# A change to a kernel

A Trainium2 kernel in raw Bass. Each change is traced through the code before it is run; then its result is given, and at the end why.

## The inputs

From the reference program:

~~~python
D_MODEL = 1024
BATCH = 1
SEQ = 512
DEPTH = 1
GRID_W = 64
CTX_LEN = 256
EPS = 1e-6
N_MOD = 6
SSD_EXPAND = 2
D_SSD = SSD_EXPAND * D_MODEL
SSD_HEADDIM = 64
SSD_HEADS = D_SSD // SSD_HEADDIM
SSD_GROUPS = 4
SSD_HPG = SSD_HEADS // SSD_GROUPS
SSD_STATE = 128
SSD_CONV = 3
SSD_CHUNK = 128
D_BC = SSD_GROUPS * SSD_STATE
D_XBC = D_SSD + 2 * D_BC
DT_MIN = 1e-3
DT_MAX = 1e-1
ATT_HEADS = 16
ATT_KV_HEADS = 4
ATT_GROUP = ATT_HEADS // ATT_KV_HEADS
ATT_HEADDIM = 64
WINDOW = 128
ATT_BLOCK = 128
D_Q = ATT_HEADS * ATT_HEADDIM
D_KV = ATT_KV_HEADS * ATT_HEADDIM
ROPE_BASE = 10000.0
D_FF = 2816
FFN_CONV = 3
N_BRANCH = 2
Z0 = 0
XBC0 = Z0 + D_SSD
DT0 = XBC0 + D_XBC
Q0 = DT0 + 2 * SSD_HEADS
K0 = Q0 + D_Q
V0 = K0 + D_KV
G0 = V0 + D_KV
D_IN = G0 + N_BRANCH * D_MODEL
CHUNK = 64
MEM_LEN = 256
NEG = -1e30
FOX_HEAD_DIM = 64
D_FOX = 3 * D_MODEL // 4
FOX_HEADS = D_FOX // FOX_HEAD_DIM
Q_BLOCK = 128
D_S5 = 3 * D_MODEL // 4
S5_GROUP = 16
S5_GROUPS = D_S5 // S5_GROUP
def setup_inputs(seed=0):
    out = dict(first_inputs(seed))
    for name, value in second_inputs(seed + 1).items():
        if name != "x":
            out[name + "_2"] = value
    return out
def setup_inputs(seed=0):
    import zlib
    import numpy as np
    out = dict(_drawn_inputs(seed))
    spreads = {}
    factors = {'ctx': 3.76,
     'b_mod': 5.101,
     'norm1_g': 4.253,
     'norm2_g': 3.496,
     'ssd_conv_b': 8.0,
     'ssd_d': 51.156,
     'ssd_norm_g': 6.457,
     'att_sink': 8.0,
     'ffn_conv_b': 8.0,
     'g_norm_2': 8.0,
     'g_mem_norm_2': 8.0,
     'g_final_2': 8.349,
     'b_merge_2': 41.701,
     'lam_re_2': 64.0,
     'lam_im_2': 64.0,
     'log_step_2': 62.712,
     's5_b_re_2': 64.0,
     's5_b_im_2': 64.0,
     's5_c_re_2': 64.0,
     's5_c_im_2': 64.0,
     'b_glu_2': 64.0}
    for name, (base, spread) in spreads.items():
        noise = np.random.default_rng([zlib.crc32(name.encode()), seed]).standard_normal(out[name].shape)
        drawn = base * np.exp(spread * noise) if base else spread * noise
        out[name] = __import__('jax').numpy.asarray(drawn.astype(out[name].dtype))
    for name, factor in factors.items():
        out[name] = (out[name] * factor).astype(out[name].dtype)
    return out
~~~

## The kernel

This version passes the check below. Parts that the changes do not touch are left out, as marked.

~~~python
from contextlib import ExitStack
import numpy as np
import concourse.bass as bass
from concourse import mybir
ALU = mybir.AluOpType
ACT = mybir.ActivationFunctionType
F32 = mybir.dt.float32
F32R = mybir.dt.float32r
BF16 = mybir.dt.bfloat16
AXX = mybir.AxisListType.X
P = 128
EPS = 1e-6
# ... lines 13 to 15 left out
AHEAD = 2
# ... lines 17 to 36 left out
    def wait_ge(self, points):
        for name, v in points:
            if self.seen.get(name, 0) < v:
                self.seen[name] = v
                self.e.wait_ge(self.sems[name], v)
# ... lines 42 to 44 left out
    def __init__(self, table, sems, sem, name, engine=None, by=1):
        sems[name] = sem
        self.table, self.sem, self.name, self.engine, self.by, self.n = table, sem, name, engine, by, 0
    def mark(self, *events):
        self.n += self.by
        if self.engine is not None:
            self.engine.recent = (self.name, self.n)
        for k in events:
            self.table.points.setdefault(k, []).append((self.name, self.n))
        return self.sem, self.by
# ... lines 55 to 63 left out
        before, self.users[k] = self.users[k], use
# ... lines 65 to 77 left out
    at, done, out = [0] * len(tasks), [0.0] * len(tasks), []
# ... lines 79 to 217 left out
    last = [(SHARE["gf"], [("gf", 5)]), (0.0, [("gfout", 5)])]
# ... lines 219 to 329 left out
    first, rest = window_steps()
# ... lines 331 to 385 left out
QUARTERS = {"a11b11": (0, 0), "a12b21": (4, 0), "s4b22": (4, 256)}
# ... lines 387 to 430 left out
    if g is None or s in DUO:
# ... lines 432 to 434 left out
class Plan:
    def __init__(self):
        self.order = order()
        self.blocks, self.first, self.upto, self.pair, self.loads = [], {}, [], [], []
# ... lines 439 to 477 left out
        first = [self.first[s] for s in self.order[a:b] if s in self.first]
        lo, hi = min(first) + AHEAD, max(first) + AHEAD + 1
        own = {self.first[s] for s in (("mk", 2), ("mk", 3), ("mv", 1, 0), ("mv", 1, 1), ("o2", 1), ("o2", 3), ("o2", 5), ("o2", 7)) if s in self.first}
        self.low = ["dve" if lo <= p < hi or p in own else "pool" for p in range(len(self.blocks))]
def program(nc, A, out, plan, before):
    ctx = ExitStack()
    with ctx:
        table, sems = Table(), {}
        def signal(name, engine=None, by=1):
            return Signal(table, sems, ctx.enter_context(nc.semaphore(name)), name, engine, by)
        def at(*event):
            return before.points[event] if before else []
# ... lines 490 to 496 left out
        PE, ACTE, DVE, POOL, SP = (Engine(e, sems, n) for e, n in (
            (nc.tensor, "PE"), (nc.scalar, "ACT"), (nc.vector, "DVE"), (nc.gpsimd, "POOL"), (nc.sync, "SP")))
        FOUR = (PE, ACTE, DVE, POOL)
        gemm_done, mod_done, sums_done, turned = (signal(n, PE) for n in ("gemm_done", "mod_done", "sums_done", "turned"))
        ssd_done, scores_done, mixed, s5_done = (signal(n, PE) for n in ("ssd_done", "scores_done", "mixed", "s5_done"))
        w_high, x_high, a_moved, a_func, a_step = (signal(n, ACTE) for n in ("w_high", "x_high", "a_moved", "a_func", "a_step"))
        v_wlow, v_xlow, v_moved, v_made, v_step = (signal(n, DVE) for n in ("v_wlow", "v_xlow", "v_moved", "v_made", "v_step"))
# ... lines 504 to 522 left out
        def small(name, shape, dt=F32):
            n = int(np.prod(shape[1:])) * (2 if dt == BF16 else 4)
            o = cursor[0]
            cursor[0] += (n + 31) // 32 * 32
            assert cursor[0] <= 50 * 1024
            return nc.alloc_sbuf_tensor_at(name, shape, dt, offset=384 + o)
        ps = ctx.enter_context(nc.psum_tensor("ps", [P, 8, 512], F32))
# ... lines 530 to 537 left out
        nst = small("nst", [P, 9, 8])
        power = small("power", [P, 1])
        tmp16 = small("tmp16", [P, 16])
        sink3, sinkt, pick3 = sbuf("sink3", [P, 16], 223.25, BF16), sbuf("sinkt", [P, 2, 16], 223.28125, BF16), sbuf("pick3", [P, 1], 223.34375, BF16)
        modS = small("modS", [P, 48, 2])
        A1 = small("A1", [P, 8, 2])
        A2 = small("A2", [P, 8])
        pk_ = small("pk_", [P, 17, 24])
# ... lines 546 to 592 left out
        sml = sbuf("small", [P, 8, 4], 214.25)
# ... lines 594 to 637 left out
        dd5 = small("dd5", [P, 6, 16])
# ... lines 639 to 650 left out
        as_time = lambda x: x.rearrange("p (j t) -> p j t", t=8)
        quads = lambda x: x.rearrange("p (i j) -> p i j", j=64)
        X2 = sbuf("X2", [P, 4, 1024], 134)
        T_h = [sbuf(f"T{n}h", [P, 4, 256], kb, F32R)[:, :, :] for n, kb in enumerate((134, 142, 50))] + [H_h[:, 0:4, 256:512]]
        T_l = [sbuf(f"T{n}l", [P, 4, 256], kb, F32R)[:, :, :] for n, kb in enumerate((138, 146, 198))] + [H_l[:, 0:4, 256:512]]
        tq = sbuf("tq", [P, 3, 4, 256], 162)
        part = sbuf("part", [P, 4, 256], 218)
        xrow = sbuf("xrow", [P, 4, 512], 134)
# ... lines 659 to 665 stand in the diff
            "hT": (lambda k: hT_h[:, k, :], lambda k: hT_l[:, k, :]),
            "qp": (lambda k: qp_h[:, k, :], lambda k: qp_l[:, k, :]),
            "yp": (lambda k: yp_h[:, k, :], lambda k: yp_l[:, k, :]),
            "mp": (lambda k: mp[:, k, :], lambda k: mp[:, 8 + k, :]),
            "h2": (lambda k: h2_h[:, k, :], lambda k: h2_l[:, k, :]),
            "pr": (lambda k: pr_h[:, k, :], lambda k: pr_l[:, k, :]),
            "hm": (lambda k: hm_h[:, k, :], lambda k: hm_l[:, k, :]),
            "hn": (lambda k: hn_h[:, k, :], lambda k: hn_l[:, k, :]),
# ... lines 674 to 689 left out
        def bank(use, ring, wide=1):
            if ring == OLDEST:
                b = min((0, 1, 3, 4, 5, 6, 7), key=lambda j: given[j])
            else:
                i = turn.get(ring, 0)
                turn[ring] = i + 1
                b = ring[i % len(ring)]
            for j in range(b, b + wide):
                given[j] = max(given) + 1
            for j in range(b, b + wide):
                if bank_user[j] is not None:
                    PE.wait_ge(at("out of", bank_user[j]))
                bank_user[j] = use
            table.slots["bank", use] = b
            return b
        def mod_piece(j, n):
            i = 4 * j + n
# ... lines 707 to 712 stand in the diff
        def heads(x):
            return x.rearrange("p (r q) -> p r q", q=64)
        def scaled(i):
            return xw[:, i, :] if i < 2 else xwc[:, i - 2, :]
        def head_scale(x):
            return x.unsqueeze(2).to_broadcast([P, 8, 64])
        flat = lambda x: x.rearrange("p a b -> p (a b)")
# ... lines 720 to 725 left out
        def window(i):
            n = i % 4
            lo, hi = max(n - 1, 0), min(n + 1, 3)
            nw = hi - lo + 1
            return n, i // 4, lo, hi, nw, 512 - nw * 128, nw * 128 + 257
# ... lines 731 to 744 left out
        def fence(engine, name):
            told = {"PE": [turned, ssd_done, sums_done] if name == "ssd" else [], "ACT": [x_high, a_moved, a_func, a_step], "DVE": [v_xlow, v_moved, v_made, v_step], "POOL": [p_xlow, p_made, p_step]}
            table.points["at fence", name, engine.name] = sum((x.so_far() for x in told[engine.name]), []) or engine.here()
# ... lines 748 to 750 left out
        def tensor_program():
# ... lines 752 to 759 left out
            def gemm(s):
                w, m, kt, x, cols = gemm_of(s)
                hi, lo = PAIR[x]
                banks = [bank((s, t0), ring_of_gemms[0]) for t0, _ in cols]
                for n, k0 in enumerate(range(0, kt, 8)):
# ... lines 765 to 768 left out
                    for (t0, t1), b in zip(cols, banks):
                        o = ps[:, b, 0:t1 - t0]
                        for k in range(k0, k0 + kk):
                            c = slice((k - k0) * 128, (k - k0 + 1) * 128)
                            PE.wait_ge(at("pair", x, k))
                            e.matmul(o, whi[:, i, c], hi(k)[:, t0:t1], start=(k == 0), stop=False)
                            e.matmul(o, whi[:, i, c], lo(k)[:, t0:t1], start=False, stop=False)
                            if s in FRESH:
                                PE.wait_ge(at("split", p))
                                last = e.matmul(o, wlo[:, i, c], hi(k)[:, t0:t1], start=False, stop=(k == kt - 1))
                        for k in range(k0, k0 + kk) if s not in FRESH else ():
                            c = slice((k - k0) * 128, (k - k0 + 1) * 128)
                            if k in (k0, k0 + 4):
                                PE.wait_ge(at("first half" if k == k0 else "split", p))
                            last = e.matmul(o, wlo[:, i, c], hi(k)[:, t0:t1], start=False, stop=(k == kt - 1))
                        events = [("gemm", s, t0)] * (k0 + 8 >= kt) + [("used", p)] * (t0 == cols[-1][0])
                        last.then_inc(*gemm_done.mark(*events))
            def seven(s):
# ... lines 787 to 789 left out
                todo = ((("a11b11", 0), ("a22t4", 512)), (("a12b21", 0),), (("s1t1", 0), ("s2t2", 512)), (("s3t3", 0), ("s4b22", 512)))[part_of]
                PE.wait_ge(at("high", p))
                for group in [todo] if part_of >= 2 else [(x,) for x in todo]:
                    for name, c0 in group:
# ... lines 794 to 796 left out
                        hi, lo = (PAIR["H"][n] if name in QUARTERS else None for n in (0, 1))
                        for k in range(4):
                            if name in QUARTERS:
                                k0, t0 = QUARTERS[name]
                                xh, xl = hi(k0 + k)[:, t0:t0 + 256], lo(k0 + k)[:, t0:t0 + 256]
# ... lines 802 to 806 left out
                    for name, c0 in group:
# ... lines 808 to 816 left out
                        events = [("used", p)] * (name == todo[-1][0]) + [("gemm", ("gl", q, 2 * j + 1), 0)] * (name == "s4b22")
                        last.then_inc(*gemm_done.mark(("product", name, q, j), *events))
            def narrow(s, M, x, cols):
                p = plan.first[s]
                i = plan.pair[p] % PAIRS
                hi, lo = PAIR[x]
                PE.wait_ge(at("split", p))
                for t0, t1 in cols:
                    o = ps[0:M, bank((s, t0), ring_of_gemms[0]), 0:t1 - t0]
                    for k in range(8):
                        c = slice(k * M, (k + 1) * M)
                        PE.wait_ge(at("pair", x, k))
                        e.matmul(o, whi[:, i, c], hi(k)[:, t0:t1], start=(k == 0), stop=False)
                        e.matmul(o, whi[:, i, c], lo(k)[:, t0:t1], start=False, stop=False)
                        last = e.matmul(o, wlo[:, i, c], hi(k)[:, t0:t1], start=False, stop=(k == 7))
                    last.then_inc(*gemm_done.mark(("gemm", s, t0), *[("used", p)] * (t1 == cols[-1][1])))
            def add_up(n, j, names):
                b = bank(("stat", n), {"in": (5,), "mem": ring_of_gemms[0]}.get(n, (7,))) if j == 0 else bank_of(("stat", n))
                for i, name in enumerate(names):
                    buf, T, KT, ring = NORM[name]
                    x = buf[:, slot(ring.name, (name, j)), :]
                    PE.wait_ge(at("square", name, j))
# ... lines 839 to 841 left out
                    last.then_inc(*sums_done.mark(("free", ring.name, (name, j)), *[("sum", n)] * (j == KT - 1 and i == len(names) - 1)))
            def spread(use, row, T, ring, ready):
# ... lines 844 to 846 left out
                for t in range(T // 128):
                    last = e.transpose(o[:, t * 128:(t + 1) * 128], nst[:, row, t:t + 1].to_broadcast([P, 128]), ident)
                last.then_inc(*sums_done.mark(("spread",) + use))
            def token_major(s):
# ... lines 851 to 853 left out
                hi, lo = PAIR[x]
# ... lines 855 to 857 left out
                t = slice(c * 128, (c + 1) * 128)
                for k in range(8):
                    i = plan.pair[p + k // 4] % PAIRS
                    w = slice((k % 4) * 256, (k % 4 + 1) * 256)
# ... lines 862 to 864 left out
                    e.matmul(o, hi(k)[:, t], whi[:, i, w], start=(k == 0), stop=False)
                    e.matmul(o, lo(k)[:, t], whi[:, i, w], start=False, stop=False)
                for k in range(8):
                    i = plan.pair[p + k // 4] % PAIRS
                    w = slice((k % 4) * 256, (k % 4 + 1) * 256)
                    if k % 4 == 0:
                        PE.wait_ge(at("split", p + k // 4))
                    last = e.matmul(o, hi(k)[:, t], wlo[:, i, w], start=False, stop=(k == 7))
                last.then_inc(*gemm_done.mark(("gemm", s), *[("used", p), ("used", p + 1)] * (c == last_c)))
            for s in plan.order:
# ... lines 875 to 877 left out
                elif k == "total" and s[1] == "in":
                    b = bank(("stat", s[1]), (5,))
                    PE.wait_ge(at("squares", s[1]))
                    for t in range(6):
                        last = e.matmul(ps[:, b, t:t + 1], acc1[:, t * 128:(t + 1) * 128], ones[:, 0:1], start=True, stop=True)
                    last.then_inc(*sums_done.mark(("sum", s[1])))
                elif k == "total":
# ... lines 885 to 887 left out
                    PE.wait_ge(at("squares", n))
                    for i, (name, x) in enumerate(zip(parts_of(n), accs)):
                        y = None if n != "x1" else sq4[:, slot("sq4", (name, 7)), :]
                        if y is not None:
                            PE.wait_ge(at("square", name, 7))
                        for t in range(nb):
                            o, c = i * nb + t, slice(t * 128, (t + 1) * 128)
# ... lines 895 to 897 left out
                    last.then_inc(*sums_done.mark(("sum", n), *[("free", "sq4", (name, 7)) for name in parts_of(n) if n == "x1"]))
                elif k == "duo":
                    two, q = s[1:3], s[3]
                    hi, lo = PAIR[gemm_of(two[0])[3]]
# ... lines 902 to 907 left out
                    for x in two:
                        p = plan.first[x]
                        i, b = plan.pair[p] % PAIRS, bank_of((x, 0))
                        c = slice(q * 128, (q + 1) * 128)
                        e.matmul(ps[:, b, :], whi[:, i, c], hi(q), start=(q == 0), stop=False)
                        e.matmul(ps[:, b, :], whi[:, i, c], lo(q), start=False, stop=False)
                    for x in two:
# ... lines 915 to 918 left out
                        for r in {0: (), 1: (), 2: (0, 1, 2)}.get(q, (q,)):
                            c = slice(r * 128, (r + 1) * 128)
                            last = e.matmul(ps[:, b, :], wlo[:, i, c], hi(r), start=False, stop=(r == 7))
# ... lines 922 to 932 left out
                elif k in ("o2", "o2t"):
                    hi, lo = PAIR["mp2"]
                    if k == "o2":
                        q = s[1]
                        p = plan.first["o2", q]
                        wh, wl = home(p)
                        todo = [(2 * c + h, slice(c * 128, c * 128 + 128), slice(h * 512, h * 512 + 512)) for c in (0, 1) for h in (0, 1)]
                        PE.wait_ge(at("high", p))
                        PE.wait_ge(at("pair", "mp2", q))
                        for b, t, w in todo:
                            if q == 0:
                                bank(("o2", b // 2, b % 2), (b,))
                            e.matmul(ps[:, b, :], hi(q)[:, t], wh[:, w], start=(q == 0), stop=False)
                            e.matmul(ps[:, b, :], lo(q)[:, t], wh[:, w], start=False, stop=False)
                        PE.wait_ge(at("split", p))
                        for b, t, w in todo:
                            last = e.matmul(ps[:, b, :], hi(q)[:, t], wl[:, w], start=False, stop=(q == 7))
                            if q == 7:
                                last.then_inc(*gemm_done.mark(("o2", b // 2, b % 2)))
                        todo = []
# ... lines 953 to 969 stand in the diff
                    _, n, half = s
                    hi, lo = PAIR["hn"]
                    PE.wait_ge(at("memory again"))
                    p = plan.first[s]
                    i = plan.pair[p] % PAIRS
                    PE.wait_ge(at("high", p))
                    for c in (0, 1):
                        use = ("tm", "w_mv", n, c)
                        o = ps[:, bank(use, ring_of_gemms[0]) if half == 0 else bank_of(use), 0:256]
                        t = slice(c * 128, (c + 1) * 128)
                        for q in range(4):
                            k, w = 4 * half + q, slice(q * 256, (q + 1) * 256)
                            e.matmul(o, hi(k)[:, t], whi[:, i, w], start=(k == 0), stop=False)
                            e.matmul(o, lo(k)[:, t], whi[:, i, w], start=False, stop=False)
                    PE.wait_ge(at("split", p))
                    for c in (0, 1):
                        use = ("tm", "w_mv", n, c)
                        o = ps[:, bank_of(use), 0:256]
                        t = slice(c * 128, (c + 1) * 128)
                        for q in range(4):
                            k, w = 4 * half + q, slice(q * 256, (q + 1) * 256)
                            last = e.matmul(o, hi(k)[:, t], wlo[:, i, w], start=False, stop=(k == 7))
# ... lines 992 to 1022 left out
                elif k == "dtx":
# ... lines 1024 to 1032 left out
                    hi, lo = PAIR["hT"]
                    q = s[1]
                    PE.wait_ge(at("pair", "hT", q))
                    c = slice(q * 128, (q + 1) * 128)
                    for (t0, t1), b in zip(ALL, banks[2:]):
                        o = ps[:, b, 0:t1 - t0]
                        e.matmul(o, whi[:, wx, c], hi(q)[:, t0:t1], start=(q == 0), stop=False)
                        e.matmul(o, whi[:, wx, c], lo(q)[:, t0:t1], start=False, stop=False)
                        last = e.matmul(o, wlo[:, wx, c], hi(q)[:, t0:t1], start=False, stop=(q == 7))
                        if q == 7:
                            last.then_inc(*gemm_done.mark(("gemm", x, t0), *[("used", px)] * (t1 == LT)))
                    for (t0, t1), b in zip(ALL, banks[:2]):
                        if q:
                            e.matmul(ps[0:64, b, 0:t1 - t0], whi[:, wd, q * 128:q * 128 + 64], lo(q)[:, t0:t1], start=False, stop=False)
                        last = e.matmul(ps[:, b, 0:t1 - t0], whi[:, wd, q * 128:q * 128 + 128], hi(q)[:, t0:t1], start=(q == 0), stop=(q == 7))
                        if q == 0:
                            e.matmul(ps[0:64, b, 0:t1 - t0], whi[:, wd, 0:64], lo(0)[:, t0:t1], start=False, stop=False)
# ... lines 1050 to 1122 left out
                elif k == "ysum":
                    b = bank(("stat", "y"), ring_of_gemms[0])
                    PE.wait_ge(at("squares", "y"))
                    for t in range(4):
                        last = e.matmul(ps[:, b, t:t + 1], acc[:, t * 128:(t + 1) * 128], ones[:, 0:1], start=True, stop=True)
                    last.then_inc(*sums_done.mark(("sum", "y")))
# ... lines 1129 to 1154 left out
                elif k == "score":
                    _, i, j = s
                    n, kv, lo, hi, nw, w0, Wd = window(i)
# ... lines 1158 to 1182 left out
                elif k == "pv":
                    i = s[1]
                    n, kv, lo, hi, nw, w0, Wd = window(i)
# ... lines 1186 to 1242 left out
                elif k == "fscore":
# ... lines 1244 to 1246 left out
                    if n != 1:
# ... lines 1248 to 1250 left out
                        PE.wait_ge(at("forget row", h))
# ... lines 1252 to 1305 left out
        def scalar_program():
# ... lines 1307 to 1321 left out
            def square(n, k, x, scale=1.0):
                buf, T, _, ring = NORM[n]
                if k == 0 and buf is sq4:
                    before_it = {"x2": "x1", "x2f": "x1", }.get(n)
                    if before_it:
                        ACTE.wait_ge(at("sum", before_it))
# ... lines 1328 to 1330 left out
                e.activation(dst, x, ACT.Square, scale=scale).then_inc(*a_func.mark(("square", n, k)))
# ... lines 1332 to 1343 left out
            def exp_row(dst, S, sm, event, ready, *drained):
                ACTE.wait_ge(ready)
                e.activation(dst, S, ACT.Exp, bias=sm[:, 1:2], accum_out=sm[:, 2:3]).then_inc(*a_func.mark(event, *drained))
# ... lines 1347 to 1349 left out
            for t, s in enumerate(plan.order):
# ... lines 1351 to 1366 left out
                elif k == "h1":
                    j = s[1]
                    ACTE.wait_ge(at("by root", 6) + at("a1", 6) if j == 6 else at("h", j))
# ... lines 1370 to 1378 left out
                elif k == "dt":
# ... lines 1380 to 1384 left out
                    elif s[1] == 1:
                        ACTE.wait_ge(at("row constants"))
# ... lines 1387 to 1477 left out
                elif k == "zsum":
# ... lines 1479 to 1481 left out
                    e.activation(sq[:, i, :], yg[:, j, :], ACT.Square).then_inc(*a_func.mark(("y squared", m)))
# ... lines 1483 to 1535 left out
                elif k == "score":
                    _, i, j = s
                    n, kv, lo, hi, nw, w0, Wd = window(i)
# ... lines 1539 to 1650 left out
                elif k == "s5gelu":
# ... lines 1652 to 1655 left out
                    e.activation(sq[:, i, :], y, ACT.Square).then_inc(*a_func.mark(("y5 squared", m)))
# ... lines 1657 to 1780 left out
                            ACTE.wait_ge(at("pair", "ym2", j))
                    high_part("mp2", m, sq[:, m % 2, :], *at("joined", m))
                elif k == "xturn":
                    _, half, c = s
                    ACTE.wait_ge(at("x turned by rows", half, c))
                    if half:
                        ACTE.wait_ge(at("x row kept", 0, c))
# ... lines 1788 to 1800 stand in the diff
                    e.activation(X2[:, c, 0:512], X2[:, c, 0:512], ACT.Copy, scale=nst[:, 3, c:c + 1]).then_inc(*a_step.mark(("result", c, 0)))
        raw_ring = Ring(table, "raw", [0, 1])
        rt_ring = Ring(table, "rt", [0, 1])
        ua_ring = Ring(table, "ua", [0, 1, 2, 3])
        ub_ring = Ring(table, "ub", [0, 1])
        z5_ring = Ring(table, "z5", [0, 1])
        gr_ring = Ring(table, "gr", [2, 3, 4, 5, 6, 7, 0, 1])
# ... lines 1808 to 1813 stand in the diff
                    low[0] += 1
                    if plan.pair[p] is None or plan.low[p] != "dve":
                        continue
                    n, (h, l) = plan.blocks[p][1], home(p)
                    DVE.wait_ge(at("high", p))
                    e.tensor_tensor(l, raww[:, p % RAWS, 0:n], h.bitcast(F32), ALU.subtract).then_inc(
                        *v_wlow.mark(("first half", p), ("split", p), ("raw free", p)))
            low = [0]
            def after_last():
                DVE.wait_ge(DVE.here())
# ... lines 1824 to 1829 left out
            def inverse_root(n, nb, row, sums, inv, *events):
                y, r0, a, r = (nst[:, row + i, 0:nb] for i in range(4))
                if sums is not None:
                    e.tensor_scalar(y, sums, inv, EPS, ALU.mult, ALU.add).then_inc(*v_moved.mark(("mean square", n), *events))
                DVE.wait_ge(at("first root", n))
                e.scalar_tensor_tensor(out=a, in0=y, scalar=-0.5, in1=r0, op0=ALU.mult, op1=ALU.mult).then_inc(*v_step.mark())
                after_last()
                e.tensor_tensor(a, a, r0, ALU.mult).then_inc(*v_step.mark())
                after_last()
                e.scalar_tensor_tensor(out=r, in0=a, scalar=1.5, in1=r0, op0=ALU.add, op1=ALU.mult).then_inc(*v_made.mark(("root", n)))
# ... lines 1840 to 1855 left out
            def rms(n):
                nb = {"in": 6, "mem": 2}.get(n, 4)
                sums = nst[:, 8, :]
                DVE.wait_ge(at("sum", n))
# ... lines 1860 to 1862 left out
                if n == "x2":
                    y, t = nst[:, 0, :], nst[:, 4, :]
                    e.tensor_scalar(y[:, 0:4], sums[:, 0:4], 1.0 / 1024, EPS, ALU.mult, ALU.add).then_inc(*v_moved.mark(("out of", ("stat", n))))
# ... lines 1866 to 1871 left out
                    e.tensor_scalar(y[:, 4:8], y[:, 4:8], EPS, None, ALU.add).then_inc(*v_step.mark(("mean square", n)))
                    inverse_root(n, 8, 0, None, None)
                    after_last()
                    e.tensor_tensor(nst[:, 8, 0:4], nst[:, 3, 0:4], nst[:, 3, 4:8], ALU.mult).then_inc(*v_made.mark(("root", "x3")))
# ... lines 1876 to 1907 left out
            def normalise(x, sm, ready, event):
# ... lines 1909 to 1911 left out
                e.tensor_scalar(x, x, sm[:, 3:4], None, ALU.mult).then_inc(*v_made.mark(event))
# ... lines 1913 to 1915 left out
            def x_to_end(g, d, n):
# ... lines 1917 to 1922 left out
                e.tensor_tensor(heads(scaled(i)), heads(xtok[:, c, :]), head_scale(wdec[:, c, h0:h0 + 8]), ALU.mult).then_inc(
                    *v_made.mark(("xw", g, d, n)))
# ... lines 1925 to 1940 left out
            def ts(o, a, s1, s2, o1, o2, *events):
# ... lines 1942 to 1944 left out
                else:
                    e.tensor_scalar(o, a, s1, s2, o1, o2).then_inc(*v_step.mark(*events))
# ... lines 1947 to 1965 left out
            def power_step(op, *events):
# ... lines 1967 to 1976 left out
                elif kind == "turn":
                    after_last()
                    for t in range(8):
                        e.tensor_copy(arev[:, :, :, t], apow[:, :, :, 7 - t]).then_inc(*v_made.mark(*[("factor powers",)] * (t == 7)))
# ... lines 1981 to 1996 left out
            for t, s in enumerate(plan.order):
                k = s[0]
                split_low(plan.upto[t])
                if k == "init":
                    DVE.wait_ge(at("vectors"))
                    e.memset(cs_[:, :], 0.0).then_inc(*v_made.mark())
# ... lines 2003 to 2007 left out
                    e.tensor_scalar(cs_[:, 0:16], cs_[:, 0:16], 0.5, None, ALU.mult).then_inc(*v_made.mark(("silu c",)))
# ... lines 2009 to 2011 left out
                    e.tensor_tensor(V("gn", 0, 8), V("gn", 0, 8), V("fg", 0, 8), ALU.mult).then_inc(*v_made.mark())
                    DVE.wait_ge(at("constants"))
                    e.tensor_copy(maskb[:, 0, :], ident).then_inc(*v_made.mark())
                    e.tensor_copy(maskb[:, 1:3, :].rearrange("p a b -> p (a b)"), cst[:, 512:768]).then_inc(*v_made.mark(("bf16 masks",)))
                    after_last()
                elif k == "norm1":
                    for j in range(1, 8):
                        DVE.wait_ge(at("square", "in", j - 1) + at("square", "in", j))
# ... lines 2020 to 2047 left out
                elif k == "modout":
# ... lines 2049 to 2051 left out
                    if j < 4:
# ... lines 2053 to 2059 left out
                        e.scalar_tensor_tensor(out=A1[:, two, :], in0=modS[:, 8 + 2 * j:10 + 2 * j, :], scalar=1.0,
                                               in1=V("g1", 2 * j, 2).unsqueeze(2).to_broadcast([P, 2, 2]),
                                               op0=ALU.add, op1=ALU.mult).then_inc(*v_made.mark(("a1", 2 * j), ("a1", 2 * j + 1)))
# ... lines 2063 to 2066 left out
                    if j == 9:
                        after_last()
                        e.tensor_scalar(A2[:, :], modS[:, 32:40, 0], 1.0, None, ALU.add).then_inc(*v_made.mark())
                        after_last()
                        e.tensor_tensor(A2[:, :], A2[:, :], V("g2", 0, 8), ALU.mult).then_inc(*v_made.mark(("a2",)))
# ... lines 2072 to 2079 left out
                elif s == ("hv", 6):
                    DVE.wait_ge(at("free", "hv", 4))
                    DVE.wait_ge(at("a1", 6) + at("by root", 6))
# ... lines 2083 to 2098 left out
                elif k == "dt":
                    x, u, w, o = flat(dt_), flat(csm), flat(wdec), flat(etot)
                    if s[1] == 1:
                        DVE.wait_ge(at("dt turned"))
                        DVE.wait_ge(at("row constants"))
# ... lines 2104 to 2195 left out
                elif k == "cscale":
# ... lines 2197 to 2199 left out
                    e.tensor_tensor(outer(g, c, d), outer(g, c, d), CTs[g % 2][:, c * 128:(c + 1) * 128].unsqueeze(1).to_broadcast([P, 8, 128]),
                                    ALU.mult).then_inc(*v_made.mark(("C scaled", g, c, d), *[("group read", g)] * (c == 3)))
# ... lines 2202 to 2217 left out
                elif k == "zgate":
# ... lines 2219 to 2224 left out
                    e.tensor_tensor(yg[:, j, :], yg[:, j, :], z, ALU.mult).then_inc(*v_made.mark(("y gated", m)))
                elif k == "zsum":
# ... lines 2227 to 2229 left out
                    if m == 0:
                        e.tensor_copy(acc[:, :], z).then_inc(*v_made.mark(("free", "sq", ("zgate", m)), ("sum so far", "y", m)))
                    else:
                        DVE.wait_ge(at("sum so far", "y", m - 1))
                        e.tensor_tensor(acc[:, :], acc[:, :], z, ALU.add).then_inc(
                            *v_made.mark(("free", "sq", ("zgate", m)), ("sum so far", "y", m), *[("squares", "y")] * (m == 15)))
                elif k == "ysum":
                    DVE.wait_ge(at("sum", "y"))
                    e.tensor_copy(nst[:, 8, 0:4], ps[:, bank_of(("stat", "y")), 0:4]).then_inc(*v_moved.mark(("out of", ("stat", "y"))))
                elif k == "a2":
                    sinks, rest = rows[:, 128:144], tmp16[:, :]
                    DVE.wait_ge(at("row constants"))
# ... lines 2242 to 2268 left out
                elif k == "qrot":
# ... lines 2270 to 2277 left out
                    e.tensor_tensor(x, x, y, ALU.add).then_inc(*v_made.mark(("rotated", m), ("free", "rt", m)))
# ... lines 2279 to 2283 left out
                elif k == "score":
                    _, i, j = s
                    n, kv, lo, hi, nw, w0, Wd = window(i)
# ... lines 2287 to 2358 left out
                elif k == "sums":
                    n, j = s[1:]
                    for name, x in zip(parts_of(n), TOTAL[n][0]):
                        if 0 < j < (8 if n == "x2" else 7):
                            DVE.wait_ge(at("square", name, 0) + at("square", name, j))
# ... lines 2364 to 2367 left out
                elif k == "memsq" and s[1]:
                    j = s[1]
                    DVE.wait_ge(at("square", "mem", 0) + at("square", "mem", j))
# ... lines 2371 to 2400 left out
                elif k == "s5zero":
                    e.memset(Tp[:, :, :], 0.0).then_inc(*v_made.mark(("no kernel",)))
# ... lines 2403 to 2442 left out
                elif k == "s5bar":
# ... lines 2444 to 2452 left out
                    e.memset(Hp[:, :, :, :, :], 0.0).then_inc(*v_made.mark(("B bar",)))
# ... lines 2454 to 2565 left out
                elif k == "gfout":
# ... lines 2567 to 2571 left out
                    e.tensor_tensor(yf[:, m, :], x, yf[:, m, :], ALU.mult).then_inc(*v_made.mark(("free", "sq", src)))
# ... lines 2573 to 2592 left out
                elif k == "mpv":
# ... lines 2594 to 2596 left out
                    e.tensor_tensor(ym[:, h, :], ym[:, h, :], ps[:, bank_of(s), :], ALU.mult).then_inc(*v_made.mark(("out of", s)))
# ... lines 2598 to 2605 left out
                elif k == "glu":
# ... lines 2607 to 2612 left out
                    e.tensor_tensor(as_time(sg5[:, m, :]), in_time(m), as_time(sg5[:, m, :]), ALU.mult).then_inc(*v_made.mark(("y5 gated", m)))
# ... lines 2614 to 2622 left out
                elif k == "quarter":
                    n = s[1]
                    H = lambda k0, t0: (H_h[:, k0:k0 + 4, t0:t0 + 256].bitcast(F32), H_l[:, k0:k0 + 4, t0:t0 + 256].bitcast(F32))
                    whole = lambda i, k0, t0: e.tensor_tensor(tq[:, i, :, :], *H(k0, t0), ALU.add).then_inc(*v_step.mark())
                    differ = lambda i, a, b, t: e.tensor_tensor(tq[:, i, :, :], tq[:, a, :, :], tq[:, b, :, :], ALU.subtract).then_inc(
                        *v_made.mark(("term made", t)))
# ... lines 2629 to 2653 left out
                elif k == "weight sum":
# ... lines 2655 to 2657 left out
                    front, back = slice(0, 512), slice(512, 1024)
                    DVE.wait_ge(at("raw free", p + i - 2))
                    if i == 0:
# ... lines 2661 to 2664 left out
                        e.tensor_tensor(c[:, back], c[:, front], a[:, front], ALU.subtract).then_inc(*v_made.mark(("landed", p + 2)))
                    else:
                        e.tensor_tensor(d[:, front], a[:, front], b[:, back], ALU.subtract).then_inc(*v_step.mark(("raw free", p)))
                        after_last()
                        e.tensor_tensor(d[:, back], b[:, front], c[:, back], ALU.subtract).then_inc(
                            *v_made.mark(("landed", p + 3), ("raw free", p + 1), ("raw free", p + 2)))
# ... lines 2671 to 2703 left out
                elif k == "join":
# ... lines 2705 to 2708 left out
                    if m >= 2:
                        DVE.wait_ge(at("free", "join", m - 2))
                    after_last()
                    e.scalar_tensor_tensor(out=sq[:, m % 2, :], in0=b, scalar=0.25, in1=a, op0=ALU.mult, op1=ALU.add).then_inc(
                        *v_made.mark(("joined", m), ("free", "gr", (0, m)), ("free", "gr", (1, m))))
                elif k == "tile":
                    c = s[1]
                    y, r0, a, r = (nst[:, i, c:c + 1] for i in range(4))
# ... lines 2717 to 2722 stand in the diff
                        e.scalar_tensor_tensor(out=x, in0=ps[:, 2 * c + h, :], scalar=0.25, in1=x, op0=ALU.mult, op1=ALU.add).then_inc(
                            *v_moved.mark(("out of", ("o2", c, h)), ("x4", c, h)))
                    for h in (0, 1):
                        DVE.wait_ge(at("row sum", c, h))
                        if h == 0:
                            e.tensor_scalar(y, sum4[:, c, 0:1], 1.0 / 1024, EPS, ALU.mult, ALU.add).then_inc(*v_step.mark())
                        else:
                            after_last()
                            e.scalar_tensor_tensor(out=y, in0=sum4[:, c, 1:2], scalar=1.0 / 1024, in1=y, op0=ALU.mult, op1=ALU.add).then_inc(
                                *v_step.mark(("mean square", "x4", c)))
                    for h in (0, 1):
                        x = X2[:, c, h * 512:h * 512 + 512]
                        e.tensor_tensor(x, x, gains[:, h * 512:h * 512 + 512], ALU.mult).then_inc(*v_step.mark(("gained", c, h)))
                    DVE.wait_ge(at("first root", "x4", c))
                    after_last()
                    e.scalar_tensor_tensor(out=a, in0=y, scalar=-0.5, in1=r0, op0=ALU.mult, op1=ALU.mult).then_inc(*v_step.mark())
                    after_last()
                    e.tensor_tensor(a, a, r0, ALU.mult).then_inc(*v_step.mark())
                    after_last()
                    e.scalar_tensor_tensor(out=r, in0=a, scalar=1.5, in1=r0, op0=ALU.add, op1=ALU.mult).then_inc(*v_made.mark(("root", "x4", c)))
                    after_last()
                    e.tensor_scalar(X2[:, c, 512:1024], X2[:, c, 512:1024], r, None, ALU.mult).then_inc(*v_step.mark(("result", c, 1)))
        def pool_program():
            e = POOL.e
            low = [0]
            def split_low(upto):
                while low[0] < min(upto, len(plan.blocks)):
                    p = low[0]
                    low[0] += 1
                    if plan.pair[p] is None or plan.low[p] != "pool":
                        continue
# ... lines 2754 to 2758 left out
                    if n == 1024:
# ... lines 2760 to 2762 left out
                        continue
                    e.tensor_tensor(o, x, h.bitcast(F32), ALU.subtract).then_inc(*p_wlow.mark(("first half", p), ("split", p), ("raw free", p)))
            def after_last():
                POOL.wait_ge(POOL.here())
            def first_root(n, nb, row):
                POOL.wait_ge(at("mean square", n))
                e.tensor_tensor(nst[:, row + 1, 0:nb], nst[:, row, 0:nb], power[:, :].to_broadcast([P, nb]), ALU.pow).then_inc(
                    *p_step.mark(("first root", n)))
                if n in ("x1", "x2"):
                    POOL.wait_ge(at("root", n))
# ... lines 2773 to 2778 left out
            for t, s in enumerate(plan.order):
# ... lines 2780 to 2796 left out
                elif k == "root" or k == "rms" and s[1] not in ("y", "mem", "in", "x1", "x2"):
                    n = s[1]
                    first_root(n, {"in": 6, "mem": 2, "x2": 8}.get(n, 4), 0)
                elif k == "tile":
                    c = s[1]
                    POOL.wait_ge(at("mean square", "x4", c))
                    e.tensor_tensor(nst[:, 1, c:c + 1], nst[:, 0, c:c + 1], power[:, :], ALU.pow).then_inc(*p_step.mark(("first root", "x4", c)))
# ... lines 2804 to 2815 left out
                elif k == "kst" and s[1]:
                    kv = s[1]
                    r = slice(kv % 2 * 64, kv % 2 * 64 + 64)
# ... lines 2819 to 2824 left out
                elif k == "qrot" and s[1] < 8:
# ... lines 2826 to 2828 left out
                    for half in (0, 1):
                        r, o = slice(64 * half, 64 * half + 64), slice(64 - 64 * half, 128 - 64 * half)
# ... lines 2831 to 2920 left out
        def sync_program():
# ... lines 2922 to 2947 left out
            for t, s in enumerate(plan.order):
                k = s[0]
                if k == "init":
# ... lines 2951 to 2957 left out
                    e.dma_start(rows[:, :], A["rows"]).then_inc(*row_in.mark(("row constants",)))
# ... lines 2959 to 3010 left out
                elif k == "xturn":
                    _, half, c = s
                    SP.wait_ge(at("x row", half, c))
# ... lines 3014 to 3053 left out
                elif k in ("forget", "fqout"):
# ... lines 3055 to 3058 left out
                    if k == "forget" or 0 < m < 6:
                        for h in (2 * m, 2 * m + 1):
                            if h >= 4:
                                SP.wait_ge(at("fscores", h - 4, 3))
                            e.dma_start(fqk(h, 1)[64:65, :], FT[h:h + 1, :]).then_inc(*f_row[h % 4].mark(("forget row", h)))
# ... lines 3064 to 3068 left out
                elif k == "xback":
                    others(SP, "glu")
                    SP.wait_ge(at("gemm", ("gl", 2, 7), 0))
                    e.dma_start(X2[:, :, :], A["xsc"]).then_inc(*x_back.mark(("x back",)))
                    e.dma_start(gains[:, :], A["gains"].to_broadcast([P, 1024])).then_inc(*gain_in.mark(("gains",)))
                elif k == "tile":
                    c = s[1]
                    for h in (0, 1):
                        SP.wait_ge(at("result", c, h))
                        e.dma_start(out[:, c, h * 512:h * 512 + 512], X2[:, c, h * 512:h * 512 + 512]).then_inc(*o_out.mark())
# ... lines 3079 to 3092 left out
    I = {k: _np.asarray(v) for k, v in inputs.items()}
# ... lines 3094 to 3201 left out
~~~

## The check

Each version is built for the chip and then run in the instruction-level simulator with its race detector on. The run must end, and the outputs must be finite and agree with the reference within bounds. A version can fail by a data race, a semaphore race, a deadlock, NaN or inf, wrong values, a read of memory that it has not written, or a refusal by the build. The simulator fills memory that was never written with NaN and refuses most reads of bytes that still belong to an earlier tile.

## Change 1, to the kernel above

~~~diff
--- before.py
+++ after.py
@@ -659,7 +659,7 @@
         o2h, o2l = sbuf("o2h", [P, 5, 1024], 58, F32R), sbuf("o2l", [P, 5, 1024], 78, F32R)
         gains = sbuf("gains", [P, 1024], 198)
         squares = sbuf("squares", [P, 2, 512], 98)
-        sum4 = small("sum4", [P, 4, 2])
+        sum4 = small("sum4", [P, 4, 3])
         mp2_h = sbuf("mp2_h", [P, 8, L], 114, F32R)
         mp2_l = [sbuf("mp2_l", [P, 2, L], 130, F32R), sbuf("mp2_m", [P, 6, L], 162, F32R)]
         PAIR = {
@@ -707,6 +707,8 @@
             return i, modw[0][:, i, :] if i < 6 else modw[1][:, i - 6, :] if i < 15 else modw[2][:, 0, :]
         def bank_of(use):
             return slot("bank", use)
+        def columns(c, h):
+            return (h * 512, h * 512 + 512) if c < 3 or h == 0 else (256 + h * 256, 512 + h * 256)
         def fscores(h, n):
             a = 128 if n == 1 else 0
             return ps[:, bank_of(("fscore", h, 0 if n == 1 else n)), a:a + (n + 1) * 128]
@@ -953,17 +955,20 @@
                     elif s[1] == 2:
                         todo = [(2, h, q) for q in range(8) for h in (0, 1)]
                     else:
-                        todo = [(3, h, q) for h in (0, 1) for q in range(8)]
+                        todo = [(3, h, q) for h in (0, 1, 2) for q in range(8)]
                     for c, h, q in todo:
                         p = plan.first["o2", q]
-                        b = bank(("o2", c, h), (2 * c + h,)) if q == 0 else 2 * c + h
+                        b, n0, n1 = 2 * c + h if h < 2 else 0, *columns(c, h)
+                        if q == 0:
+                            bank(("o2", c, h), (b,))
                         PE.wait_ge(at("split", p))
                         PE.wait_ge(at("pair", "mp2", q))
-                        w, t = slice(h * 512, h * 512 + 512), slice(c * 128, c * 128 + 128)
+                        w, t = slice(n0, n1), slice(c * 128, c * 128 + 128)
+                        o = ps[:, b, n0 % 512:n0 % 512 + n1 - n0]
                         wh, wl = home(p)
-                        e.matmul(ps[:, b, :], hi(q)[:, t], wh[:, w], start=(q == 0), stop=False)
-                        e.matmul(ps[:, b, :], hi(q)[:, t], wl[:, w], start=False, stop=False)
-                        last = e.matmul(ps[:, b, :], lo(q)[:, t], wh[:, w], start=False, stop=(q == 7))
+                        e.matmul(o, hi(q)[:, t], wh[:, w], start=(q == 0), stop=False)
+                        e.matmul(o, hi(q)[:, t], wl[:, w], start=False, stop=False)
+                        last = e.matmul(o, lo(q)[:, t], wh[:, w], start=False, stop=(q == 7))
                         if q == 7:
                             last.then_inc(*gemm_done.mark(("o2", c, h)))
                 elif k == "mv":
@@ -1788,13 +1793,14 @@
                     e.copy(xrow[:, c, :], ps[:, bank_of(s), :]).then_inc(*a_moved.mark(("out of", s), ("x row", half, c)))
                 elif k == "tile":
                     c = s[1]
-                    for h in (0, 1):
+                    for h in (0, 1, 2) if c == 3 else (0, 1):
+                        n0, n1 = columns(c, h)
                         ACTE.wait_ge(at("x4", c, h))
                         if c == 0 and h == 0:
                             ACTE.wait_ge(at("gemm", ("gl", 2, 7), 0))
                         elif h == 0:
                             ACTE.wait_ge(at("root", "x4", c - 1))
-                        e.activation(squares[:, h, :], X2[:, c, h * 512:h * 512 + 512], ACT.Square, accum_out=sum4[:, c, h:h + 1]).then_inc(
+                        e.activation(squares[:, min(h, 1), n0 % 512:n0 % 512 + n1 - n0], X2[:, c, n0:n1], ACT.Square, accum_out=sum4[:, c, h:h + 1]).then_inc(
                             *a_func.mark(("row sum", c, h)))
                     ACTE.wait_ge(at("root", "x4", c))
                     ACTE.wait_ge(at("gained", c, 0))
@@ -1808,6 +1814,38 @@
         vt2_ring, vt3_ring = Ring(table, "vt2", [0, 1]), Ring(table, "vt3", [0, 1])
         def vector_program():
             e = DVE.e
+            def last_tile():
+                y, r0, a, r = (nst[:, i, 3:4] for i in range(4))
+                def gained(h):
+                    n0, n1 = columns(3, h)
+                    x = X2[:, 3, n0:n1]
+                    e.tensor_tensor(x, x, gains[:, n0:n1], ALU.mult).then_inc(*v_step.mark(("gained", 3, h)))
+                for h in (0, 1, 2):
+                    n0, n1 = columns(3, h)
+                    DVE.wait_ge(at("o2", 3, h))
+                    x = X2[:, 3, n0:n1]
+                    b = (6, 7, 0)[h]
+                    e.scalar_tensor_tensor(out=x, in0=ps[:, b, n0 % 512:n0 % 512 + n1 - n0], scalar=0.25, in1=x, op0=ALU.mult, op1=ALU.add).then_inc(
+                        *v_moved.mark(("out of", ("o2", 3, h)), ("x4", 3, h)))
+                    if h == 0:
+                        DVE.wait_ge(at("row sum", 3, 0))
+                        e.tensor_scalar(y, sum4[:, 3, 0:1], 1.0 / 1024, EPS, ALU.mult, ALU.add).then_inc(*v_step.mark())
+                        gained(0)
+                    else:
+                        DVE.wait_ge(at("row sum", 3, h))
+                        after_last()
+                        e.scalar_tensor_tensor(out=y, in0=sum4[:, 3, h:h + 1], scalar=1.0 / 1024, in1=y, op0=ALU.mult, op1=ALU.add).then_inc(
+                            *v_step.mark(*[("mean square", "x4", 3)] * (h == 2)))
+                        gained(h)
+                DVE.wait_ge(at("first root", "x4", 3))
+                after_last()
+                e.scalar_tensor_tensor(out=a, in0=y, scalar=-0.5, in1=r0, op0=ALU.mult, op1=ALU.mult).then_inc(*v_step.mark())
+                after_last()
+                e.tensor_tensor(a, a, r0, ALU.mult).then_inc(*v_step.mark())
+                after_last()
+                e.scalar_tensor_tensor(out=r, in0=a, scalar=1.5, in1=r0, op0=ALU.add, op1=ALU.mult).then_inc(*v_made.mark(("root", "x4", 3)))
+                after_last()
+                e.tensor_scalar(X2[:, 3, 512:1024], X2[:, 3, 512:1024], r, None, ALU.mult).then_inc(*v_step.mark(("result", 3, 1)))
             def split_low(upto):
                 while low[0] < min(upto, len(plan.blocks)):
                     p = low[0]
@@ -2717,6 +2755,9 @@
                     if c == 0:
                         DVE.wait_ge(at("x back"))
                         DVE.wait_ge(at("gains"))
+                    if c == 3:
+                        last_tile()
+                        continue
                     for h in (0, 1):
                         DVE.wait_ge(at("o2", c, h))
                         x = X2[:, c, h * 512:h * 512 + 512]
~~~

### Trace

1. Hunks in order.
 - `sum4` goes from [P,4,2] to [P,4,3].
 - `columns(c, h)` is new.
 - PE `o2t`: tile 3 takes three column groups, the third in PSUM bank 0.
 - ACT `tile`: three squares for c = 3, writing parts of `squares[:, 1, :]` and `sum4[:, 3, 2]`.
 - DVE: new `last_tile()` touching X2 row 3, banks 6, 7 and 0, `nst[:, 0:4, 3]`, `sum4`, and signals v_moved, v_step and v_made.
 - DVE `tile`: c = 3 calls it and continues.

2. Space and shape. The old `sum4` is 4*2*4 = 32 bytes and the new one 48, rounded to 64 by `(n + 31) // 32 * 32`. The cursor grows by 32 bytes against `assert cursor[0] <= 50 * 1024`. The full total cannot be formed from the printed lines. No small tensor is taken after `sum4`, so none moves. Index h = 2 is inside the new last dimension.

3. `columns`. For c < 3: (0,512) and (512,1024). For c = 3: h = 0 gives (0,512); h = 1 gives (256+256, 512+256) = (512,768); h = 2 gives (768,1024). The 1024 columns are covered once, with no gap.

4. PE. `b, n0, n1 = 2 * c + h if h < 2 else 0, *columns(c, h)` parses as the conditional followed by the unpacked pair. For c = 2, h = 1: b = 5, n0 = 512, o = `ps[:, 5, 0:512]`, as before. For c = 3: bank 6 0:512; bank 7 0:256; bank 0 256:512 (768 % 512 = 256). Output and moving widths both match, 256 and 256. The 256-column float32r moving width already occurs in the `QUARTERS` products. Every group stays within one 2 KiB bank.

5. Does bank 0 still hold someone's data when group (3,2) starts? `bank(("o2", 3, 2), (0,))` waits `at("out of", bank_user[0])`. The last shown user is ("o2",0,0), taken by `bank(("o2", b // 2, b % 2), (b,))` at q = 0. DVE marks that event on the scalar_tensor_tensor of tile 0, h = 0, which is its only reader. PE therefore writes bank 0 only after that read has completed. The Trainium skill's PSUM page says a first matmul clears the written bits of the whole bank in the quadrants it touches; bank 0 has no open group then, and bank 7 has only the one group. Meanwhile DVE may read bank 6 or 7, which are different banks.

6. Can that wait close a cycle? Tile 0 on DVE needs ("o2",0,0), x back and gains, none of which depends on tile 3's matmuls. PE issues groups 0, 1, 2 in turn. DVE in `last_tile` waits ("o2",3,0), then ("row sum",3,0). ACT gives the latter after ("x4",3,0) and ("root","x4",2); the root is an earlier DVE instruction. For h = 1 and h = 2, DVE marks x4 before it waits for the row sum, and ACT asks only for that x4. POOL answers after ("mean square","x4",3), which is marked at h == 2, and DVE waits for `first root` afterwards. Everything moves forward.

7. Names. Events ("o2",3,2), ("x4",3,2), ("row sum",3,2), ("out of",("o2",3,2)) and ("gained",3,h) each have a marker in the new code. ("root","x4",3), ("result",3,1) and ("mean square","x4",3) are still marked once each. `after_last` is defined later in the same function, but before the loop that calls `last_tile`, so the closure resolves. The `continue` skips only the rest of the last branch.

8. X2 row 3. scalar_tensor_tensor writes the piece; ACT squares it after x4; DVE waits for the row sum, then `gained(h)` rewrites it. That wait covers both ACT's read and, through ACT, DVE's own write. Row-sum reads of `sum4[:, 3, h]` follow the same wait. The third input `gains` was awaited at c == 0.

9. `squares`: h = 1 writes `[:, 1, 0:256]`, h = 2 `[:, 1, 256:512]`; `min(h, 1)` keeps the index legal. No other reader is printed. Previous contents come from tile 2 on ACT, whose row sums precede root 2, awaited at h = 0.

10. y at `nst[:, 0, 3]`. For h = 0, tensor_scalar writes y on v_step, then `gained(0)`, then the next piece's scalar_tensor_tensor on v_moved. At h = 1, `after_last()` waits the most recent mark, which is v_moved and not y's v_step count. Could y be stale? The VectorE queue is strict FIFO, and the Trainium skill's VectorE page reports that the next operation waits for the pipe to empty, and that one intervening DVE operation already removes a stale same-engine read. Two full-width operations lie between, and the later one's completion is awaited. A detector that counted only the awaited semaphore and did not take in-order completion on the engine would object here; no printed line says it does. At h = 2 the same pattern repeats.

11. The tail. After `gained(2)` on v_step, `after_last()` awaits that count, which includes `gained(1)`'s and y's increments on the same semaphore. a, a*r0 and r each follow an `after_last()`. The final tensor_scalar scales 512:1024 after both pieces are gained. ACT scales 0:512 after root and ("gained",3,0). SP's stores wait ("result",3,h), unchanged in coverage.

12. Values. y = (s0/1024 + EPS) + s1/1024 + s2/1024, the same mean square in three parts. Pieces are scaled by 0.25 and added to X2 as before. The DVE operands have one PSUM input each, and POOL touches no PSUM.

13. Weighing. No certain fault appears. The riskiest new access is PE's write to bank 0, closed by `PE.wait_ge(at("out of", bank_user[j]))`. The remaining doubts are the y accumulation ordered through v_moved, and the 32 bytes whose total is not printed. The forecast is a pass.

Verdict before the run: it passes the check (chance of passing: 85 in 100).

### Result

The version passed the check. It also gave the right result on a Trainium2 chip.

## Why change 1 passed

A near version failed with a data race:

~~~text
PsumBankConflict: PSUM bank conflict (core 0): DVE READ(ps) and the earlier PE WRITE(ps) both use PSUM bank 7, partitions 0-31, and nothing orders them: the earlier instruction is PE instruction #10127 and engine DVE is only synchronized with PE instructions through #10108.
Prior Instruction I-12293 :  PE Matmult out=[dt.float32@ps_set+3840:[[4096, 128], [1, 256]]] in=[dt.float32r@o2h_222_set+3840:[[5120, 128], [1, 256]], dt.float32r@mp2_h_227_set+3456:[[4096, 128], [1, 128]]] start_tensor_calc=False stop_tensor_calc=False tile_size=(128, 128) tile_position=(0, 0) 
[cut]
~~~

From that version to this one:

~~~diff
--- before.py
+++ after.py
@@ -959,6 +959,6 @@
                     for c, h, q in todo:
                         p = plan.first["o2", q]
-                        b, n0, n1 = 2 * c + min(h, 1), *columns(c, h)
-                        if q == 0 and h < 2:
+                        b, n0, n1 = 2 * c + h if h < 2 else 0, *columns(c, h)
+                        if q == 0:
                             bank(("o2", c, h), (b,))
                         PE.wait_ge(at("split", p))
@@ -1825,7 +1825,7 @@
                     DVE.wait_ge(at("o2", 3, h))
                     x = X2[:, 3, n0:n1]
-                    b = 6 + min(h, 1)
+                    b = (6, 7, 0)[h]
                     e.scalar_tensor_tensor(out=x, in0=ps[:, b, n0 % 512:n0 % 512 + n1 - n0], scalar=0.25, in1=x, op0=ALU.mult, op1=ALU.add).then_inc(
-                        *v_moved.mark(*[("out of", ("o2", 3, min(h, 1)))] * (h != 1), ("x4", 3, h)))
+                        *v_moved.mark(("out of", ("o2", 3, h)), ("x4", 3, h)))
                     if h == 0:
                         DVE.wait_ge(at("row sum", 3, 0))
~~~

The easiest place to break is PE writing the third column group of tile 3 while DVE still reads the second. `b, n0, n1 = 2 * c + h if h < 2 else 0, *columns(c, h)` puts groups 0, 1, 2 in banks 6, 7, 0, and DVE reads them with `b = (6, 7, 0)[h]`. Entry into bank 0 goes through `bank(("o2", c, h), (b,))`, which waits for `("out of", ("o2", 0, 0))`.

The near version used `2 * c + min(h, 1)`, so group 2 went to bank 7, columns 256:512, and `if q == 0 and h < 2` skipped the wait. DVE's bank 7 read waits only for `("o2", 3, 1)`. The PE write at ps+3840 is 7*512+256; the weight at o2h+3840 is 3*1024+768; mp2_h+3456 is 6*512+384. That makes it the first matmul for q = 6, the 19th of group 2, and 10127 - 10108 = 19, so #10108 is likely the last matmul of group 1.

The rule comes from the message and the Trainium skill's PSUM page: two engines conflict on a bank and quadrant even at disjoint columns. That page reports the collision as an error on trn2; no chip run of the near version is shown.

The trace in hindsight. The forecast was right. Step 5 decided it: it closes the wait on bank 0 and notes that DVE may then read bank 6 or 7, "which are different banks", which is what the near version lacked.

Step 10 says "Two full-width operations lie between". At h = 1 they are `gained(0)`, 512 columns, and the x4 operation, 256; at h = 2 both are 256. Its reading of `after_last()` rests on `here()`, which is left out.

Step 12 says "The DVE operands have one PSUM input each". Only the x4 scalar_tensor_tensor reads PSUM; the others read none.

The result settles both open doubts of step 13: the y sum ordered through `v_moved` was accepted and gave right values on the chip, and the 32 extra bytes fit.

To carry over. When a matmul group is split so that a reader starts on one part while PE writes the next, check that the parts lie in different PSUM banks or quadrants, or that PE waits for the read; disjoint columns of one bank and quadrant are not enough.
